# A change to a kernel

A Trainium2 kernel in raw Bass. Each change is traced through the code before it is run; then its result is given, and at the end why.

## The inputs

From the reference program:

~~~python
D_MODEL = 1024
BATCH = 1
SEQ = 1024
DEPTH = 1
DEC_BATCH = 8
DEC_SEQ = 1
PAST_LEN = 4096
PAGE_SIZE = 128
MLA_HEADS = 8
MLA_NOPE = 64
MLA_ROPE = 32
MLA_VDIM = 64
MLA_Q_RANK = 256
MLA_KV_RANK = 128
MLA_SCALE = (MLA_NOPE + MLA_ROPE) ** -0.5
ROPE_THETA = 10000.0
Q_BLOCK = 128
GLA_HEADS = 4
GLA_DK = 64
GLA_DV = 128
GLA_GATE_RANK = 16
GLA_TAU = 16.0
GLA_CHUNK = 64
MLA_WIDTH = MLA_HEADS * MLA_VDIM
GLA_WIDTH = GLA_HEADS * GLA_DV
MIX_WIDTH = MLA_WIDTH + GLA_WIDTH
IN_SPLITS = (MLA_Q_RANK, MLA_KV_RANK, MLA_ROPE, MLA_WIDTH, GLA_HEADS * GLA_DK, GLA_HEADS * GLA_DK, GLA_WIDTH, GLA_GATE_RANK, GLA_WIDTH)
IN_WIDTH = MLA_Q_RANK + MLA_KV_RANK + MLA_ROPE + MLA_WIDTH + 2 * GLA_HEADS * GLA_DK + GLA_WIDTH + GLA_GATE_RANK + GLA_WIDTH
DEEPNORM_ALPHA = (2 * DEPTH) ** 0.25
DEEPNORM_BETA = (8 * DEPTH) ** -0.25
NORM_EPS = 1e-6
kernel_name = "hybrid_mla_gla_deepnorm_adaln_step"
F32 = jnp.float32
~~~

The reference program's inputs, by name, type and shape:

~~~text
x_prompt: float32 [1, 1024, 1024]
x_sample: float32 [8, 1, 1024]
cache_kv_latent: float32 [1, 320, 128, 128]
cache_k_rope: float32 [1, 320, 128, 32]
state_gla: float32 [1, 8, 4, 64, 128]
page_table: int32 [8, 32]
c_prompt: float32 [1, 1024]
c_sample: float32 [8, 1024]
w_ada: float32 [1, 1024, 3072]
b_ada: float32 [1, 3072]
w_in: float32 [1, 1024, 2480]
q_norm_g: float32 [1, 256]
w_uq: float32 [1, 256, 768]
kv_norm_g: float32 [1, 128]
w_uk: float32 [1, 128, 8, 64]
w_uv: float32 [1, 128, 8, 64]
w_gate_up: float32 [1, 16, 256]
b_gate: float32 [1, 256]
gla_norm_g: float32 [1, 4, 128]
w_out: float32 [1, 1024, 1024]
ln_g: float32 [1, 1024]
ln_b: float32 [1, 1024]
~~~

## The kernel

This version passes the check below. Parts that the changes do not touch are left out, as marked.

~~~python
from contextlib import ExitStack
import numpy as np
import concourse.bass as bass
from concourse import mybir
F32 = mybir.dt.float32
F32R = mybir.dt.float32r
I32 = mybir.dt.int32
U8 = mybir.dt.uint8
ALU = mybir.AluOpType
ACT = mybir.ActivationFunctionType
AX_X = mybir.AxisListType.X
P = 128
D = 1024
SEQ = 1024
NB = 8
PAST, PAGE = 4096, 128
H, NOPE, ROPE, VD = 8, 64, 32, 64
QK = NOPE + ROPE
QR, KVR = 256, 128
GH, DK, DV, GR = 4, 64, 128, 16
W_CQ, W_CKV, W_KR, W_GM, W_GQ, W_GK, W_GV, W_GL, W_GG, W_END = (
# ... lines 22 to 24 left out
MLA_SCALE = float(QK) ** -0.5
GLA_SCALE = float(DK) ** -0.5
# ... lines 27 to 34 stand in the diff
SUBS = PAGE // ROWS
PAGES = P // SUBS
# ... lines 37 to 40 left out
CN = 8432
NEG = -1.0e30
LN_EXP_SET = 6
def shape_constants():
# ... lines 45 to 50 left out
    sums = np.zeros((P, LEVELS + 1, P), np.float32)
# ... lines 52 to 60 left out
    low = np.stack([m[32 * g:32 * g + 32, WIDE:, 32 * g:32 * g + 32] for g in range(4)]).reshape(P, -1)
# ... lines 62 to 68 left out
    c["rope"] = np.ascontiguousarray(
        t.reshape(T + 1, P, 2, ROPE).transpose(1, 0, 2, 3)).astype(np.float32)
    fold = np.zeros((P, 32), np.float32)
    for g in range(4):
        for b in range(NB):
# ... lines 74 to 84 stand in the diff
    c["own"] = own
    own8 = np.zeros((NB, NB), np.float32)
    own8[np.arange(NB), np.arange(NB)] = 1
# ... lines 88 to 90 left out
def hybrid_step(nc, a, o):
    with ExitStack() as ctx:
        def sb(name, shape, dt=F32):
            return ctx.enter_context(nc.sbuf_tensor("s_" + name, shape, dt))
        def sem(name):
            return ctx.enter_context(nc.semaphore(name))
        def in_turn(*uses):
            views = []
            for name, shape, dt in uses[:-1]:
# ... lines 100 to 109 stand in the diff
        KTh = kt_buf[0:QK, :].rearrange("p (h s) -> p h s", h=H)
        w_out = kt_buf[:].rearrange("p (k n) -> p k n", k=KT)
        mixT = act_buf
        ident = sb("ident", [P, P])
        after = sb("after", [P, P])
        future = sb("future", [P, P])
        N_PAIRS = (LEVELS - WIDE) * 32
# ... lines 117 to 119 left out
        rope = sb("rope", [P, T + 1, 2, ROPE])
        fold = sb("fold", [P, 32])
        own = sb("own", [P, NB, NB])
# ... lines 123 to 129 stand in the diff
        g_q = sb("g_q", [P, QR])
        g_kv = sb("g_kv", [P, KVR])
# ... lines 132 to 138 stand in the diff
        banks = ctx.enter_context(nc.psum_tensor("banks", [P, 8, 512], F32))
        taken = [0]
        def carve(n, *dims, rows=P, at=None, region=None):
            region = C if region is None else region
            start = taken[0] if at is None else at
            taken[0] = start + n
            v = region[0:rows, start:start + n]
            if len(dims) > 1:
                names = "abcd"[:len(dims)]
                v = v.rearrange(f"p ({' '.join(names)}) -> p {' '.join(names)}",
# ... lines 149 to 177 stand in the diff
        lnss = carve(2)
        rstd = carve(2)
# ... lines 180 to 198 left out
        S = carve(2 * DV, 2, DV)
        assert taken[0] <= CN, taken[0]
        act_flat = act_buf[:].rearrange("p k s -> p (k s)")
        taken[0] = 0
        sums = carve((LEVELS + 1) * P, region=act_flat)
# ... lines 204 to 206 left out
        taken[0] = 0
# ... lines 208 to 217 left out
        taken[0] = 0
# ... lines 219 to 239 left out
        taken[0] = LAST * LAT
# ... lines 241 to 244 left out
        taken[0] = 0
# ... lines 246 to 256 left out
        idx = ctx.enter_context(nc.sbuf_tensor("s_idx", [P, NSTEPS], I32))
        taken[0] = 0
        state = carve(NB * 2 * DV, NB, 2, DV, region=kt_buf)
        s_kz = carve(NB * 256, NB, 256, rows=NB, region=kt_buf)
        taken[0] = 0
        latT = [carve(4 * 512, 4, 512) for _ in range(2)]
        kroT = [carve(4 * P, 4, P) for _ in range(2)]
# ... lines 264 to 270 stand in the diff
        s_la = carve(256, rows=NB)
# ... lines 272 to 277 left out
        taken[0] = 0
        w_out_hi = carve(KT * D, KT, D, region=z_parts)
        m_hi, m_lo = ([carve(KT * P, KT, P, region=z_parts) for _ in range(2)] for _ in range(2))
        taken[0] = 0
# ... lines 282 to 292 left out
        assert taken[0] <= CN, taken[0]
# ... lines 294 to 301 stand in the diff
        chain_a = sem("chain_a")
        x_transposed = sem("x_transposed")
        x_copied = sem("x_copied")
        c_transposed = sem("c_transposed")
        ada_used = sem("ada_used")
        sproj_part = sem("sproj_part")
# ... lines 308 to 315 stand in the diff
        w_ready = sem("w_ready")
        proj_done = sem("proj_done")
        proj_copied = sem("proj_copied")
        sproj_done = sem("sproj_done")
        sproj_copied = sem("sproj_copied")
        silu_done = sem("silu_done")
# ... lines 322 to 355 left out
        sums_in = sem("sums_in")
# ... lines 357 to 441 left out
        def V(j, h):
            return z[:, j, W_GQ + VD * h:W_GQ + VD * h + VD]
        def gT(i):
# ... lines 445 to 450 stand in the diff
        def hold(eng):
            eng.sem_inc(held, 1)
        CONSTS = [
            (ident[:], a["c_ident"]), (after[:], a["c_after"]),
            (future[:], a["c_future"]), (pairs_f, a["c_pairs"]), (rope[:], a["c_rope"]),
# ... lines 456 to 462 stand in the diff
            (gain[:], a["gla_norm_g"].rearrange("h v -> v h")),
            (g_q[:], a["q_norm_g"].to_broadcast([P, QR])),
            (g_kv[:], a["kv_norm_g"].to_broadcast([P, KVR])),
# ... lines 466 to 511 stand in the diff
                sp.dma_start(o["kr_prompt"][0, 0, P * t:P * t + P, :], kr96[t % 2][:, NOPE:QK]).then_inc(kv_out[t % 2], 16)
                sp.wait_ge(a_copied, 3 * t + 3)
                sp.dma_start(KTh[NOPE:QK, 1:H, P * t:P * t + P],
                             KTh[NOPE:QK, 0:1, P * t:P * t + P].to_broadcast([ROPE, H - 1, P])).then_inc(kr_in, 16)
            sp.wait_ge(S_ready, 2 * T)
            st_p = o["st_prompt"][0, 0].rearrange("(hp par) d e -> par d hp e", par=2)
            for par in range(2):
                sp.dma_start(st_p[par], S[64 * par:64 * par + 64, :, :]).then_inc(S_out, 16)
# ... lines 520 to 547 left out
            with sp.Fori(0, T - 1, 1) as t:
# ... lines 549 to 551 left out
                sp.dma_start(o["y_prompt"][0, bass.ds(t * P, P), :], y_t).then_inc(y_out, 16)
# ... lines 553 to 557 left out
            for s_ in kv_out:
                sp.wait_ge(s_, 16 * T)
        @block.gpsimd
        def _(pool):
# ... lines 562 to 574 stand in the diff
                nc.gpsimd.memset(v, 0.0).then_inc(padded, 1)
            nc.gpsimd.memset(glT, 1.0).then_inc(padded, 1)
            nc.gpsimd.memset(S, 0.0).then_inc(padded, 1)
            nc.gpsimd.memset(attm, 0.0).then_inc(padded, 1)
# ... lines 579 to 595 left out
            def gather(n):
                at = bass.IndirectOffsetOnAxis(ap=idx[:, n:n + 1], axis=0)
# ... lines 598 to 614 left out
            def low_mixed(t, u):
                pool.wait_ge(h_hi_ready, t + (2 * KT + 1))
                hold(pool)
                nc.gpsimd.tensor_tensor(m_lo[u], mixT[:, :, bass.ds(t * P, P)], m_hi[u], ALU.subtract).then_inc(m_staged, 1)
            for t in range(2):
                low_mixed(t, t)
            with pool.Fori(1, T // 2, 1) as j:
                for u in range(2):
# ... lines 623 to 672 stand in the diff
            n_a = 0
            def rms(t):
                n0 = n_a
                nc.scalar.activation(junk[:, 0:QR], z[:, t, W_CQ:W_CKV], ACT.Square, accum_out=ss[:, 0:1]).then_inc(chain_a, 1)
                nc.scalar.activation(junk[:, QR:QR + KVR], z[:, t, W_CKV:W_KR], ACT.Square, accum_out=ss[:, 1:2]).then_inc(chain_a, 1)
                act.wait_ge(chain_a, n0 + 2)
                nc.scalar.activation(lnss[:, 0:1], ss[:, 0:1], ACT.Ln, bias=eps_t[:], scale=1.0 / QR).then_inc(chain_a, 1)
                nc.scalar.activation(lnss[:, 1:2], ss[:, 1:2], ACT.Ln, bias=eps_t[:], scale=1.0 / KVR).then_inc(chain_a, 1)
                act.wait_ge(chain_a, n0 + 4)
# ... lines 682 to 708 left out
            def soft(t):
                n0 = n_a
# ... lines 711 to 715 left out
            def decay(t, c):
                hp, half = c % 2, c // 2
# ... lines 718 to 739 left out
            def o_stats(t):
                n0 = n_a
# ... lines 742 to 797 left out
            for s in range(len(STEPS) + LAG):
                if s < len(STEPS):
# ... lines 800 to 807 left out
                    nc.scalar.activation(Pm[s % 3][:, 0:w], score_bank(s)[:, 0:w], ACT.Exp, bias=nmx[:, s % 4:s % 4 + 1],
                                         scale=MLA_SCALE, accum_out=rsum[:, s % 4:s % 4 + 1]).then_inc(p_ready, 1)
# ... lines 810 to 893 left out
            def deviation(t, rows):
                act.wait_ge(y_var, t + 1)
                nc.scalar.activation(lr[0:rows, 0:1], bag[0:rows, 1:2], ACT.Ln, bias=eps_t[0:rows], scale=1.0).then_inc(chain_a, 1)
                act.wait_ge(chain_a, t + (n_a + 11))
                nc.scalar.activation(lr[0:rows, 1:2], lr[0:rows, 0:1], ACT.Exp, scale=-0.5).then_inc(y_rstd, 1)
            deviation(0, NB)
            deviation(1, P)
            with act.Fori(0, T // 2 - 1, 1) as j:
                for u in range(2):
                    act.wait_ge(y_proj, j * 2 + (u + 3))
                    hold(act)
                    high_mixed(j * 2 + (u + 2), u)
                    deviation(j * 2 + (u + 2), P)
# ... lines 907 to 964 stand in the diff
            dve.wait_ge(padded, 8)
            dve.wait_ge(masks_ready, 1)
            def norm_rows(t):
                n0 = n_d
# ... lines 969 to 1053 left out
            for k in range(-2, T + 1):
# ... lines 1055 to 1058 left out
                if k + 2 < T:
                    n_d = gate_parts(k + 2)
                    n_d = norm_rows(k + 2)
# ... lines 1062 to 1223 left out
            nc.vector.tensor_tensor(selw, wt.unsqueeze(3).to_broadcast([P, NB, SPLITS, 32]),
                                    sel[:].unsqueeze(1).unsqueeze(1).to_broadcast([P, NB, SPLITS, 32]), ALU.mult).then_inc(f_dm, 1)
# ... lines 1226 to 1229 left out
            dve.wait_ge(chain_d, n_d)
# ... lines 1231 to 1233 left out
            nc.vector.tensor_copy(oT_lat, banks[:, 4, 0:256].rearrange("p (f x) -> p f x", f=2)).then_inc(f_dm, 1)
            dve.wait_ge(p_pe, PREP["v"])
# ... lines 1236 to 1242 stand in the diff
            def norm_out(t, rows, gate, bk):
                v = slice(0, rows)
                at = lambda c: t * 5 + (n_d + c)
# ... lines 1246 to 1249 left out
                nc.vector.scalar_tensor_tensor(out=r_t[v], in0=x_t[v], scalar=ALPHA, in1=r_t[v], op0=ALU.mult, op1=ALU.add).then_inc(chain_d, 1)
                dve.wait_ge(chain_d, at(1))
# ... lines 1252 to 1258 left out
                nc.vector.tensor_scalar(y_t[v], r_t[v], bag[v, 0:1], lr[v, 1:2], ALU.subtract, ALU.mult).then_inc(chain_d, 1)
                dve.wait_ge(chain_d, at(4))
                nc.vector.tensor_tensor(y_t[v], y_t[v], g_ln[v], ALU.mult).then_inc(chain_d, 1)
                dve.wait_ge(chain_d, at(5))
                nc.vector.tensor_tensor(y_t[v], y_t[v], b_ln[v], ALU.add).then_inc(y_ready, 1)
            norm_out(0, NB, gateS, 4)
            with dve.Fori(0, T // 2, 1) as j:
                for u in range(2):
                    norm_out(j * 2 + (u + 1), P, gateP, 2 * u)
# ... lines 1268 to 1348 stand in the diff
            pe.wait_ge(padded, 8)
            def latent_rows(t):
# ... lines 1351 to 1355 left out
                nc.tensor.transpose(banks[0:QK, 6, 384:512], kr96[t % 2], ident[:]).then_inc(a_transposed, 1)
# ... lines 1357 to 1380 left out
            def decays(t, c):
                hp, half = c % 2, c // 2
# ... lines 1383 to 1416 left out
            def far_products(t):
# ... lines 1418 to 1424 left out
                for hp in range(2):
                    for blk in range(2):
                        for par in range(2):
                            rows, c0, at = slice(64 * par, 64 * par + 64), P * hp + 64 * blk, 96 - 32 * blk
# ... lines 1429 to 1473 left out
            for k in range(-2, T + 1):
# ... lines 1475 to 1501 left out
                    gated_columns(k - 1)
# ... lines 1503 to 1508 stand in the diff
                hp = p % 4
# ... lines 1510 to 1721 left out
            last.then_inc(sproj_done, 1)
# ... lines 1723 to 1727 left out
            def project_out(t, u, first):
                pe.wait_ge(m_staged, t + 1)
                if not first:
# ... lines 1731 to 1737 stand in the diff
                        for n, (m_, w_) in enumerate(((m_hi, w_out_hi), (m_hi, w_out_lo), (m_lo, w_out_hi))):
                            last = nc.tensor.matmul(banks[:, 2 * u + q, :], m_[u][:, k, :], w_[:, k, 512 * q:512 * q + 512],
# ... lines 1740 to 1778 left out
~~~

## The check

Each version is built for the chip and then run in the instruction-level simulator with its race detector on. The run must end, and the outputs must be finite and agree with the reference within bounds. A version can fail by a data race, a semaphore race, a deadlock, NaN or inf, wrong values, a read of memory that it has not written, or a refusal by the build. The simulator fills memory that was never written with NaN and refuses most reads of bytes that still belong to an earlier tile. The race detector takes semaphore waits and drains, with what follows from them, as order. Queue order serves between TensorE's matmuls and transposes, except in the row-tile case below; on another engine it does not order a compute instruction's write after an earlier compute instruction's read, whatever the distance. It also counts as data races, when nothing orders them, two engines on one PSUM bank and 32-partition quadrant, reads included; two matmuls from different row tiles of one tiling mode into one bank and quadrant; and two Pool instructions in which different Q7 cores both read or both write the same 16 partitions, the cores being counted from each operand's start partition. A wait on an engine's compute instruction covers its earlier compute instructions. Most reads of SBUF or PSUM bytes last written under another tensor's name are refused, padding included.

## Change 1, to the kernel above

~~~diff
--- before.py
+++ after.py
@@ -27,8 +27,9 @@
 TAU = 16.0
 T = SEQ // P
 KT = D // P
-CH = 248
-NCH = W_END // CH
+EDGES = (0, 448, 956, 1462, W_GG, W_GG + 256, W_END)
+NCH = len(EDGES) - 1
+HALF = SEQ // 2
 LEVELS = 7
 WIDE = 2
 ROWS = 16
@@ -74,11 +75,12 @@
             fold[32 * g + b, b] = 1
     c["fold"] = fold
     c["sel"] = (r[:, None] % H == np.arange(32)[None, :] % H).astype(np.float32)
-    g1 = np.zeros((64, 2, P + 32), np.float32)
+    g1 = np.zeros((P, 2, P + 32), np.float32)
     for ch in range(2):
-        g1[32 * ch + NB, ch, :P] = 1
-        for b in range(NB):
-            g1[32 * ch + b, ch, P + b] = 1
+        for part in (0, 64):
+            g1[part + 32 * ch + NB, ch, :P] = 1
+            for b in range(NB):
+                g1[part + 32 * ch + b, ch, P + b] = 1
     c["pick"] = g1
     own = np.zeros((P, NB, NB), np.float32)
     own[:, np.arange(NB), np.arange(NB)] = 1
@@ -100,10 +102,13 @@
                 with nc.sbuf_tensor("s_" + name, shape, dt) as v:
                     views.append(v)
             return views + [sb(*uses[-1])]
-        z_parts, z = in_turn(("out_parts", [P, KT * D + 4 * KT * P], F32R), ("z", [P, T, W_END], F32))
-        x_buf, h_hi, w_out_lo, kt_buf = in_turn(("x", [P, KT * SEQ], F32), ("h_hi", [P, KT, SEQ], F32R),
-                                                ("w_out_lo", [P, KT, D], F32R), ("kt", [P, H * SEQ], F32))
-        hT, h_lo, act_buf = in_turn(("hT", [P, KT, SEQ], F32), ("h_lo", [P, KT, SEQ], F32R), ("mixT", [P, KT, SEQ], F32))
+        z_parts, z_r, z = in_turn(("out_parts", [P, KT * D + 4 * KT * P], F32R), ("z_r", [P, T, W_END], F32R),
+                                  ("z", [P, T, W_END], F32))
+        x_buf, h_b, w_out_lo, kt_buf = in_turn(("x", [P, KT * SEQ], F32), ("h_b", [P, 2, KT, HALF], F32R),
+                                               ("w_out_lo", [P, KT, D], F32R), ("kt", [P, H * SEQ], F32))
+        h_a, act_buf = in_turn(("h_a", [P, 2, KT, HALF], F32R), ("mixT", [P, KT, SEQ], F32))
+        h_hi = [h_a[:, 0], h_b[:, 0]]
+        h_lo = [h_a[:, 1], h_b[:, 1]]
         C_parts, C = in_turn(("w_parts", [P, CN], F32R), ("temps", [P, CN], F32))
         zs = sb("zs", [NB, W_END])
         x_all = x_buf[:].rearrange("p (t d) -> p t d", t=T)
@@ -123,7 +128,7 @@
         own8 = sb("own8", [NB, NB])
         sub = sb("sub", [P, 1])
         sel = sb("sel", [P, 32])
-        w_uq = sb("w_uq", [P, 2, H * QK])
+        F, w_uq = in_turn(("front", [P, 2 * H * QK], F32), ("w_uq", [P, 2, H * QK], F32))
         w_uk = sb("w_uk", [P, H * NOPE])
         w_uv = sb("w_uv", [P, H * VD])
         w_gu = sb("w_gu", [GR + 1, GH * DK])
@@ -132,7 +137,7 @@
         b_gt = sb("b_gt", [P, GH * DK])
         g_gla = sb("g_gla", [P, GH * DV])
         gain = sb("gain", [P, GH])
-        modB = sb("modB", [64, 512])
+        modB = sb("modB", [P, 512])
         hsT = sb("hsT", [P, KT, 32])
         eps_t = sb("eps_t", [P, 1])
         mixTs = hsT
@@ -149,29 +154,36 @@
                                 **{k: d for k, d in zip(names, dims)})
             return v
         z_flat = z[:].rearrange("p t n -> p (t n)")
-        NADA = 6
-        ada_ring = [z_flat[:, i * 3 * D:(i + 1) * 3 * D] for i in range(NADA)]
+        ada_ring = [z_flat[:, 2 * D * k:2 * D * k + 2 * D] for k in range(KT)]
+        ada_gate = z[:, :, W_END - D:W_END]
+        H0, L0 = EDGES[1], EDGES[1] + HALF
+        taken[0] = KT * 2 * D
+        c_in = carve(D, rows=9, region=z_flat)
+        modA = carve(512, region=z_flat)
         taken[0] = 0
-        c_in = carve(D, rows=9)
-        c_act = carve(D, rows=9)
-        cT = carve(KT * 32, KT, 32)
-        x_s = carve(D, rows=NB)
-        xsT = carve(KT * NB, KT, NB)
-        b_adaA = carve(512)
-        b_adaB = carve(512)
-        modA = carve(512)
-        shT = carve(KT)
-        scT = carve(KT)
-        shsT = carve(KT * NB, KT, NB)
-        scsT = carve(KT * NB, KT, NB)
-        hs_tmp = carve(KT * NB, KT, NB)
-        pairs_f = carve(N_PAIRS)
-        assert taken[0] <= CN
-        assert taken[0] <= CN - KT * CH
-        w_hi = [carve(KT * CH, KT, CH, at=i * KT * CH, region=C_parts) for i in (0, 2)]
-        w_raw, w_lo = ([carve(KT * CH, KT, CH, at=i, region=reg) for i in (CN - KT * CH, KT * CH)]
-                       for reg in (C, C_parts))
-        zs_part = carve(CH, at=6100)
+        zs_part = carve(512, region=F)
+        cT = carve(KT * 32, KT, 32, region=F)
+        xsT = carve(KT * NB, KT, NB, region=F)
+        shT = carve(KT, region=F)
+        scT = carve(KT, region=F)
+        shsT = carve(KT * NB, KT, NB, region=F)
+        scsT = carve(KT * NB, KT, NB, region=F)
+        hs_tmp = carve(KT * NB, KT, NB, region=F)
+        pairs_f = carve(N_PAIRS, region=F)
+        assert taken[0] <= 2 * H * QK
+        h_raw = [z[:, k, H0:L0] for k in range(KT)]
+        x_s = z[0:NB, T - 1, L0 + EDGES[1]:L0 + EDGES[1] + D]
+        assert taken[0] <= 2 * H * QK and KT * 2 * D + D + 512 <= (T - 1) * W_END + L0
+        def in_C(at, c, parts):
+            w = EDGES[c + 1] - EDGES[c]
+            return carve(KT * w, KT, w, at=at, region=C_parts if parts else C)
+        n4 = KT * (EDGES[5] - EDGES[4])
+        A, B = 0, CN - 2 * n4
+        w_hi = [in_C(A, 0, True), z_r[:, :, EDGES[4]:EDGES[4] + EDGES[2] - EDGES[1]], z_r[:, :, EDGES[3]:EDGES[3] + EDGES[3] - EDGES[2]],
+                z_r[:, :, EDGES[4]:EDGES[4] + EDGES[4] - EDGES[3]], in_C(A, 4, True), in_C(B, 5, True)]
+        w_raw, w_lo = ([in_C(B, 0, parts), in_C(B, 1, parts), in_C(A, 2, parts), in_C(B, 3, parts),
+                        in_C(A + n4, 4, parts), in_C(B + n4, 5, parts)] for parts in (False, True))
+        w_lo[0] = z_r[:, :, L0:L0 + EDGES[1]]
         taken[0] = 0
         junk = carve(512)
         ss = carve(2)
@@ -264,7 +276,7 @@
         sq4 = carve(H * 4 * ROPE, H, 4, ROPE, rows=NB)
         s_junk = carve(512, rows=NB)
         s_gl = s_junk
-        pick = carve(2 * (P + 32), 2, P + 32, rows=64)
+        pick = carve(2 * (P + 32), 2, P + 32)
         s_zg = carve(256, rows=NB)
         s_zn = carve(256, rows=NB)
         s_zm = carve(256, rows=NB)
@@ -294,8 +306,11 @@
         const_in = sem("const_in")
         held = sem("held")
         x_in = [sem(f"x_in{i}") for i in range(2)]
-        ada_in = [sem(f"ada_in{i}") for i in range(6)]
-        w_in_in = [sem(f"w_in_in{i}") for i in range(2)]
+        ada_in = [sem(f"ada_in{i}") for i in range(KT)]
+        gate_in = sem("gate_in")
+        gate_used = sem("gate_used")
+        uq_in = sem("uq_in")
+        w_in_in = [sem(f"w_in_in{i}") for i in range(NCH)]
         padded = sem("padded")
         masks_ready = sem("masks_ready")
         chain_d = sem("chain_d")
@@ -308,8 +323,9 @@
         mod_ready = sem("mod_ready")
         modT_done = sem("modT_done")
         hs_ready = sem("hs_ready")
-        hf_ready = sem("hf_ready")
-        hf2_ready = sem("hf2_ready")
+        modT_ready = sem("modT_ready")
+        evac_a = sem("evac_a")
+        evac_d = sem("evac_d")
         h_hi_ready = sem("h_hi_ready")
         h_ready = sem("h_ready")
         w_hi_ready = sem("w_hi_ready")
@@ -445,6 +461,15 @@
             return z[:, i, W_GM:W_GQ].rearrange("p (h s) -> p h s", h=4)
         def score_bank(s):
             return banks[:, 2 * (s % 2):2 * (s % 2) + 2, :].rearrange("p b n -> p (b n)")
+        BY_DVE = (0, 3, 6)
+        BY_ACT = tuple(k for k in range(KT) if k not in BY_DVE)
+        def x_bank(half, k):
+            return (k if k < 7 else 1) if half == 0 else 2 + k % 6
+        def w_parts_ready(c, k):
+            return k + 1 if c == 0 else KT + 2 * (c - 1) + k // 4 + 1
+        def brought(eng, half, k):
+            mine, signal = (BY_DVE, evac_d) if k in BY_DVE else (BY_ACT, evac_a)
+            eng.wait_ge(signal, half * len(mine) + mine.index(k) + 1)
         lat_rows = a["cache_kv_latent"].rearrange("n (s r) d -> (n s) (r d)", r=ROWS)
         kro_rows = a["cache_k_rope"].rearrange("n (s r) d -> (n s) (r d)", r=ROWS)
         block = ctx.enter_context(nc.Block())
@@ -456,7 +481,6 @@
             (near[:], a["c_near"]),
             (own[:], a["c_own"]), (own8[:], a["c_own8"]), (sub[:], a["c_sub"]),
             (sel[:], a["c_sel"]),
-            (w_uq[:], a["w_uq"].rearrange("(k p) n -> p k n", p=P)),
             (w_uk[:], a["w_uk"].rearrange("r h n -> r (h n)")),
             (w_uv[:], a["w_uv"].rearrange("r h n -> r (h n)")),
             (w_gu[0:GR, :], a["w_gate_up"]), (w_gu[GR:GR + 1, :], a["b_gate"]),
@@ -466,46 +490,50 @@
             (b_gt[:], a["b_gate"].to_broadcast([P, GH * DK])),
             (g_gla[:], a["gla_norm_g"].rearrange("h v -> (h v)").unsqueeze(0).to_broadcast([P, GH * DV])),
         ]
-        EARLY = [(fold[:], a["c_fold"]), (c_in[0:NB, :], a["c_sample"]), (c_in[NB:NB + 1, :], a["c_prompt"]),
-                 (x_s[:], a["x_sample"])]
+        EARLY = [(c_in[0:NB, :], a["c_sample"]), (c_in[NB:NB + 1, :], a["c_prompt"]),
+                 (x_s[:], a["x_sample"]), (fold[:], a["c_fold"])]
         for g in range(4):
-            EARLY.append((b_adaA[32 * g:32 * g + 32, :], a["b_ada"][:, 512 * g:512 * g + 512].to_broadcast([32, 512])))
+            EARLY.append((modA[32 * g:32 * g + 32, :], a["b_ada"][:, 512 * g:512 * g + 512].to_broadcast([32, 512])))
         for g in range(2):
-            EARLY.append((b_adaB[32 * g:32 * g + 32, :],
+            EARLY.append((modB[32 * g:32 * g + 32, :],
                           a["b_ada"][:, 2048 + 512 * g:2560 + 512 * g].to_broadcast([32, 512])))
         early_in = sem("early_in")
         ident_in = sem("ident_in")
         N_EARLY, N_CONST = 16 * len(EARLY), 16 * (len(CONSTS) - 1)
-        w_ada = a["w_ada"].rearrange("(k p) n -> k p n", p=P)
+        w_ada = a["w_ada"].rearrange("(k p) n -> p k n", p=P)
         w_in = a["w_in"].rearrange("(k p) n -> p k n", p=P)
         x_p = a["x_prompt"].rearrange("(t p) d -> p t d", p=P)
         @block.sync
         def _(sp):
             for s_ in FROM_ONE:
                 sp.sem_inc(s_, 1)
-            sp.dma_start(CONSTS[0][0], CONSTS[0][1]).then_inc(ident_in, 16)
-            for dst, src in EARLY:
-                sp.dma_start(dst, src).then_inc(early_in, 16)
+            def columns_in(c):
+                sp.dma_start(w_raw[c], w_in[:, :, EDGES[c]:EDGES[c + 1]]).then_inc(w_in_in[c], 16)
+            columns_in(0)
+            for k in range(KT):
+                sp.dma_start(ada_ring[k], w_ada[:, k, 0:2 * D]).then_inc(ada_in[k], 16)
             for half in range(2):
                 for t in range(half * 4, half * 4 + 4):
                     sp.dma_start(x_all[:, t, :], x_p[:, t, :]).then_inc(x_in[half], 16)
-            for k in range(KT):
-                if k >= NADA:
-                    sp.wait_ge(ada_used, k - NADA + 1)
-                sp.dma_start(ada_ring[k % NADA], w_ada[k]).then_inc(ada_in[k % NADA], 16)
-            for c in range(NCH):
-                if c == 1:
-                    sp.wait_ge(h_ready, 2 * KT)
-                    sp.wait_ge(masks_ready, 1)
-                if c >= 2:
-                    sp.wait_ge(proj_done, 8 * (c - 1))
-                sp.dma_start(w_raw[c % 2], w_in[:, :, CH * c:CH * c + CH]).then_inc(w_in_in[c % 2], 16)
-                if c == 0:
-                    with nc.allow_non_contiguous_dma(reason="gains by column"):
-                        for dst, src in CONSTS[1:]:
-                            sp.dma_start(dst, src).then_inc(const_in, 16)
+            sp.wait_ge(modT_done, 1)
+            sp.dma_start(ada_gate, w_ada[:, :, 2 * D:3 * D]).then_inc(gate_in, 16)
+            with nc.allow_non_contiguous_dma(reason="gains by column"):
+                for dst, src in CONSTS[1:]:
+                    sp.dma_start(dst, src).then_inc(const_in, 16)
+            sp.wait_ge(sproj_done, 1)
+            columns_in(1)
+            sp.wait_ge(proj_done, 8)
+            columns_in(2)
+            sp.wait_ge(proj_done, 16)
+            columns_in(3)
+            sp.wait_ge(proj_done, 24)
+            columns_in(4)
+            sp.wait_ge(proj_done, 32)
+            columns_in(5)
+            sp.wait_ge(proj_done, 8 * (NCH - 1) + T // 2)
+            sp.dma_start(sums, a["c_sums"]).then_inc(sums_in, 16)
             sp.wait_ge(proj_done, 8 * NCH)
-            sp.dma_start(sums, a["c_sums"]).then_inc(sums_in, 16)
+            sp.dma_start(w_uq[:], a["w_uq"].rearrange("(k p) n -> p k n", p=P)).then_inc(uq_in, 16)
             for t in range(T):
                 sp.wait_ge(normed, t + 1)
                 sp.dma_start(o["kv_prompt"][0, 0, P * t:P * t + P, :], ckvn[t % 2]).then_inc(kv_out[t % 2], 16)
@@ -562,13 +590,9 @@
             nc.gpsimd.memset(cT, 0.0).then_inc(padded, 1)
             nc.gpsimd.memset(hsT[:], 0.0).then_inc(padded, 1)
             nc.gpsimd.memset(eps_t[:], EPS).then_inc(padded, 1)
-            pool.wait_ge(hs_ready, 1)
-            for k in range(KT):
-                nc.gpsimd.tensor_scalar(hT[:, k, 512:], hT[:, k, 512:], scT[:, k:k + 1], shT[:, k:k + 1],
-                                        ALU.mult, ALU.add).then_inc(hf2_ready, 1)
             pool.wait_ge(const_in, N_CONST)
             nc.gpsimd.tensor_copy(masks[:], pairs_f).then_inc(masks_ready, 1)
-            pool.wait_ge(silu_done, 5)
+            pool.wait_ge(silu_done, 3)
             pool.wait_ge(proj_copied, T * NCH)
             pool.wait_ge(sproj_copied, NCH)
             for v in kr96:
@@ -623,50 +647,71 @@
                     low_mixed(j * 2 + u, u)
         @block.scalar
         def _(act):
+            act.dma_start(CONSTS[0][0], CONSTS[0][1]).then_inc(ident_in, 16)
+            for dst, src in EARLY:
+                act.dma_start(dst, src).then_inc(early_in, 16)
             act.wait_ge(early_in, N_EARLY)
-            nc.scalar.activation(c_act, c_in, ACT.Silu).then_inc(silu_done, 1)
-            def split_w(slot):
-                nc.scalar.activation(w_hi[slot], w_raw[slot], ACT.Copy).then_inc(w_hi_ready, 1)
-            act.wait_ge(c_transposed, 1)
-            act.wait_ge(w_in_in[0], 16)
+            nc.scalar.activation(c_in, c_in, ACT.Silu).then_inc(silu_done, 1)
+            def split_w(c):
+                act.wait_ge(w_in_in[c], 16)
+                for j in range(0, KT, 4):
+                    nc.scalar.activation(w_hi[c][:, j:j + 4, :], w_raw[c][:, j:j + 4, :], ACT.Copy).then_inc(w_hi_ready, 1)
             split_w(0)
-            for n in range(2 * KT):
-                k, half = n % KT, slice(512 * (n // KT), 512 * (n // KT) + 512)
-                if n < KT:
-                    act.wait_ge(hf_ready, n + 1)
-                else:
-                    act.wait_ge(hf2_ready, n - KT + 1)
-                nc.scalar.activation(h_hi[:, k, half], hT[:, k, half], ACT.Copy).then_inc(h_hi_ready, 1)
-            def copy_chunk(c, slot, arrived, func=ACT.Copy):
+            def bring(half, k):
+                act.wait_ge(x_transposed, 2 + KT * half + k)
+                if half == 1:
+                    act.wait_ge(h_ready, k + 1)
+                nc.scalar.activation(h_raw[k], banks[:, x_bank(half, k), :], ACT.Identity, bias=shT[:, k:k + 1],
+                                     scale=scT[:, k:k + 1]).then_inc(evac_a, 1)
+            def high(half, k):
+                brought(act, half, k)
+                nc.scalar.activation(h_hi[half][:, k, :], h_raw[k], ACT.Copy).then_inc(h_hi_ready, 1)
+            act.wait_ge(modT_ready, 2)
+            for half in range(2):
+                bring(half, 1)
+                high(half, 0)
+                bring(half, 2)
+                high(half, 1)
+                high(half, 2)
+                bring(half, 4)
+                high(half, 3)
+                bring(half, 5)
+                high(half, 4)
+                bring(half, 7)
+                for k in range(5, KT):
+                    high(half, k)
+            def copy_samples(c):
+                act.wait_ge(sproj_done, 2 * c + 2)
+                nc.scalar.activation(zs[:, EDGES[c]:EDGES[c + 1]], banks[0:NB, 7, 0:EDGES[c + 1] - EDGES[c]],
+                                     ACT.Silu if c >= NCH - 2 else ACT.Copy).then_inc(sproj_copied, 1)
+            def copy_chunk(c, func=ACT.Copy):
+                n = EDGES[c + 1] - EDGES[c]
                 for t in range(T):
                     act.wait_ge(proj_done, 8 * c + t + 1)
-                    hold(act)
-                    nc.scalar.activation(z[:, t, bass.ds(c * CH, CH)], banks[:, t % 6, 0:CH], func).then_inc(proj_copied, 1)
-                    if t == 2:
-                        act.wait_ge(sproj_done, 2 * c + 2)
-                        hold(act)
-                        nc.scalar.activation(zs[:, bass.ds(c * CH, CH)], banks[0:NB, 7, 0:CH], func).then_inc(sproj_copied, 1)
-                        if arrived is not None:
-                            act.wait_ge(w_in_in[1 - slot], arrived)
-                            split_w(1 - slot)
+                    nc.scalar.activation(z[:, t, EDGES[c]:EDGES[c + 1]], banks[:, t % 6, 0:n], func).then_inc(proj_copied, 1)
+                    if c + 1 < NCH and t == (3 if c == 0 else 2):
+                        split_w(c + 1)
+                    if c == 0 and t == 5:
+                        copy_samples(0)
+                    if c == 1 and t == 0:
+                        copy_samples(1)
+                    if 1 <= c < NCH - 1 and t == 5:
+                        copy_samples(c + 1)
             def silu(c0, c1, chunks):
                 act.wait_ge(proj_copied, T * chunks)
                 act.wait_ge(sproj_copied, chunks)
                 nc.scalar.activation(z[:, :, c0:c1], z[:, :, c0:c1], ACT.Silu).then_inc(silu_done, 1)
                 nc.scalar.activation(zs[:, c0:c1], zs[:, c0:c1], ACT.Silu).then_inc(silu_done, 1)
-            assert NCH % 2 == 0 and (NCH - 2) * CH >= W_GG > (NCH - 3) * CH >= W_GQ
-            copy_chunk(0, 0, 16)
-            with act.Fori(0, (NCH - 4) // 2, 1) as i:
-                for u in range(2):
-                    copy_chunk(i * 2 + (u + 1), 1 - u, i * 16 + 32)
-            silu(W_GM, W_GQ, NCH - 3)
-            for c in range(NCH - 3, NCH):
-                copy_chunk(c, c % 2, 16 * ((c + 1) // 2 + 1) if c + 1 < NCH else None,
-                           ACT.Silu if c >= NCH - 2 else ACT.Copy)
-            silu(W_GG, (NCH - 2) * CH, NCH - 2)
+            assert EDGES[2] >= W_GQ and W_GG == EDGES[4]
+            for c in range(3):
+                copy_chunk(c)
+            silu(W_GM, W_GQ, 3)
+            copy_chunk(3)
+            copy_chunk(4, ACT.Silu)
+            copy_chunk(5, ACT.Silu)
             act.wait_ge(proj_copied, T * NCH)
             act.wait_ge(sproj_copied, NCH)
-            act.wait_ge(silu_done, 5)
+            act.wait_ge(silu_done, 3)
             act.wait_ge(padded, 3)
             act.add_instruction(mybir.InstLoadActFuncSet(name=nc.get_next_instruction_name(), act_func_set_id=LN_EXP_SET,
                                                          ins=[], outs=[]))
@@ -907,58 +952,72 @@
             deviation(T, P)
         @block.vector
         def _(dve):
-            for n in range(2 * KT):
-                k, half = n // 2, n % 2
-                dve.wait_ge(x_transposed, n + 1)
-                nc.vector.tensor_copy(hT[:, k, 512 * half:512 * half + 512], banks[:, n % 4, :]).then_inc(x_copied, 1)
-            dve.wait_ge(x_transposed, 2 * KT + 1)
+            dve.wait_ge(x_transposed, 1)
             nc.vector.tensor_copy(xsT, banks[:, 4, 0:KT * NB].rearrange("p (k b) -> p k b", k=KT)).then_inc(x_copied, 1)
             dve.wait_ge(c_transposed, 1)
             dve.wait_ge(padded, 1)
             nc.vector.tensor_copy(cT[:, :, 0:9], banks[:, 5, 0:KT * 9].rearrange("p (k b) -> p k b", k=KT)).then_inc(x_copied, 1)
+            def low_w(c):
+                for j in range(2):
+                    dve.wait_ge(w_hi_ready, 2 * c + j + 1)
+                    part = slice(4 * j, 4 * j + 4)
+                    nc.vector.tensor_tensor(w_lo[c][:, part, :], w_raw[c][:, part, :], w_hi[c][:, part, :], ALU.subtract).then_inc(w_ready, 1)
+            for k in range(KT):
+                dve.wait_ge(w_hi_ready, k // 4 + 1)
+                dve.wait_ge(ada_used, min(KT, (k * W_END + L0 + EDGES[1] - 1) // (2 * D) + 1))
+                nc.vector.tensor_tensor(w_lo[0][:, k, :], w_raw[0][:, k, :], w_hi[0][:, k, :], ALU.subtract).then_inc(w_ready, 1)
             dve.wait_ge(ada_used, KT)
-            nc.vector.tensor_tensor(modA, banks[:, 6, :], b_adaA, ALU.add).then_inc(mod_ready, 1)
-            nc.vector.tensor_tensor(modB[:], banks[0:64, 7, :], b_adaB[0:64, :], ALU.add).then_inc(mod_ready, 1)
+            dve.wait_ge(early_in, N_EARLY)
+            nc.vector.tensor_tensor(modA, banks[:, 6, :], modA, ALU.add).then_inc(mod_ready, 1)
             dve.wait_ge(modT_done, 1)
-            mt = banks[:, 0, :].rearrange("p (s g r) -> p s g r", s=4, g=4)
+            mt = banks[:, 7, :].rearrange("p (s g r) -> p s g r", s=4, g=4)
             kv = lambda t_: t_.rearrange("p (g s) -> p g s", g=2)
-            nc.vector.tensor_copy(kv(shT), mt[:, :, 0:2, NB].rearrange("p s g -> p g s")).then_inc(chain_d, 1)
-            nc.vector.tensor_scalar(kv(scT), mt[:, :, 2:4, NB].rearrange("p s g -> p g s"), 1.0, None, ALU.add).then_inc(chain_d, 1)
-            for g in range(2):
-                nc.vector.tensor_copy(shsT[:, 4 * g:4 * g + 4, :], mt[:, :, g, 0:NB]).then_inc(chain_d, 1)
-                nc.vector.tensor_scalar(scsT[:, 4 * g:4 * g + 4, :], mt[:, :, 2 + g, 0:NB], 1.0, None, ALU.add).then_inc(chain_d, 1)
-            dve.wait_ge(chain_d, 6)
-            dve.wait_ge(x_copied, 2 * KT + 1)
-            nc.vector.tensor_tensor(hs_tmp, xsT, scsT, ALU.mult).then_inc(chain_d, 1)
-            dve.wait_ge(chain_d, 7)
-            dve.wait_ge(padded, 2)
-            nc.vector.tensor_tensor(hsT[:, :, 0:NB], hs_tmp, shsT, ALU.add).then_inc(hs_ready, 1)
-            def low_parts(n):
-                k, half = n % KT, slice(512 * (n // KT), 512 * (n // KT) + 512)
-                dve.wait_ge(h_hi_ready, n + 1)
-                if n >= KT:
-                    dve.wait_ge(hf2_ready, n - KT + 1)
-                nc.vector.tensor_tensor(h_lo[:, k, half], hT[:, k, half], h_hi[:, k, half], ALU.subtract).then_inc(h_ready, 1)
-            def fold_chunk(c, slot):
+            nc.vector.tensor_copy(kv(shT), mt[:, :, 0:2, NB].rearrange("p s g -> p g s")).then_inc(modT_ready, 1)
+            nc.vector.tensor_scalar(kv(scT), mt[:, :, 2:4, NB].rearrange("p s g -> p g s"), 1.0, None, ALU.add).then_inc(modT_ready, 1)
+            dve.wait_ge(modT_ready, 2)
+            def bring(half, k):
+                dve.wait_ge(x_transposed, 2 + KT * half + k)
+                if half == 1:
+                    dve.wait_ge(h_ready, k + 1)
+                    dve.wait_ge(h_hi_ready, k + 1)
+                nc.vector.tensor_scalar(h_raw[k], banks[:, x_bank(half, k), :], scT[:, k:k + 1], shT[:, k:k + 1],
+                                        ALU.mult, ALU.add).then_inc(evac_d, 1)
+            def low(half, k):
+                dve.wait_ge(h_hi_ready, KT * half + k + 1)
+                if half == 1:
+                    dve.wait_ge(x_transposed, 1 + 2 * KT)
+                nc.vector.tensor_tensor(h_lo[half][:, k, :], h_raw[k], h_hi[half][:, k, :], ALU.subtract).then_inc(h_ready, 1)
+            for half in range(2):
+                bring(half, 0)
+                if half == 0:
+                    for g in range(2):
+                        nc.vector.tensor_copy(shsT[:, 4 * g:4 * g + 4, :], mt[:, :, g, 0:NB]).then_inc(chain_d, 1)
+                        nc.vector.tensor_scalar(scsT[:, 4 * g:4 * g + 4, :], mt[:, :, 2 + g, 0:NB], 1.0, None, ALU.add).then_inc(chain_d, 1)
+                low(half, 0)
+                bring(half, 3)
+                low(half, 1)
+                low(half, 2)
+                bring(half, 6)
+                for k in range(3, KT):
+                    low(half, k)
+                if half == 0:
+                    dve.wait_ge(chain_d, 4)
+                    dve.wait_ge(x_copied, 1)
+                    nc.vector.tensor_tensor(hs_tmp, xsT, scsT, ALU.mult).then_inc(chain_d, 1)
+                    dve.wait_ge(chain_d, 5)
+                    dve.wait_ge(padded, 2)
+                    nc.vector.tensor_tensor(hsT[:, :, 0:NB], hs_tmp, shsT, ALU.add).then_inc(hs_ready, 1)
+            dve.wait_ge(gate_used, 1)
+            nc.vector.tensor_tensor(modB[0:64], banks[0:64, 7, :], modB[0:64], ALU.add).then_inc(mod_ready, 1)
+            nc.vector.tensor_copy(modB[64:P], banks[64:P, 7, :]).then_inc(mod_ready, 1)
+            for c in range(NCH):
+                n = EDGES[c + 1] - EDGES[c]
                 dve.wait_ge(sproj_done, 2 * c + 1)
-                nc.vector.tensor_copy(zs_part, banks[:, 6, 0:CH]).then_inc(sproj_part, 1)
-                dve.wait_ge(w_hi_ready, c + 1)
-                nc.vector.tensor_tensor(w_lo[slot], w_raw[slot], w_hi[slot], ALU.subtract).then_inc(w_ready, 1)
-            for n in range(KT):
-                nc.vector.tensor_scalar(hT[:, n, 0:512], hT[:, n, 0:512], scT[:, n:n + 1], shT[:, n:n + 1],
-                                        ALU.mult, ALU.add).then_inc(hf_ready, 1)
-                if n > 1:
-                    low_parts(n - 2)
-                if n == 4:
-                    fold_chunk(0, 0)
-            for n in range(KT - 2, 2 * KT):
-                low_parts(n)
-            with dve.Fori(0, (NCH - 2) // 2, 1) as i:
-                for u in range(2):
-                    fold_chunk(i * 2 + (u + 1), 1 - u)
-            fold_chunk(NCH - 1, 1)
-            n_d = 7
-            dve.wait_ge(silu_done, 5)
+                nc.vector.tensor_copy(zs_part[:, 0:n], banks[:, 6, 0:n]).then_inc(sproj_part, 1)
+                if c > 0:
+                    low_w(c)
+            n_d = 5
+            dve.wait_ge(silu_done, 3)
             dve.wait_ge(proj_copied, T * NCH)
             dve.wait_ge(sproj_copied, NCH)
             dve.wait_ge(const_in, N_CONST)
@@ -1236,7 +1295,7 @@
             nc.vector.tensor_tensor(mixTs[:, 0:4, 0:NB], banks[:, 1, 0:32].rearrange("p (k b) -> p k b", k=4), s_gmT, ALU.mult).then_inc(f_mix, 1)
             dve.wait_ge(sproj_done, 2 * NCH + 1)
             for k in range(KT):
-                dve.wait_ge(w_hi_ready, NCH + k + 1)
+                dve.wait_ge(w_hi_ready, 2 * NCH + k + 1)
                 nc.vector.tensor_tensor(w_out_lo[:, k, :], w_out[:, k, :], w_out_hi[:, k, :], ALU.subtract).then_inc(w_ready, 1)
             dve.wait_ge(ln_in, 32)
             dve.wait_ge(gate_bc, 5)
@@ -1268,81 +1327,109 @@
         @block.tensor
         def _(pe):
             pe.wait_ge(ident_in, 16)
-            for n in range(2 * KT):
-                k, half = n // 2, n % 2
-                if n < 2:
-                    pe.wait_ge(x_in[half], 64)
-                if n >= 4:
-                    pe.wait_ge(x_copied, n - 3)
-                for t in range(4):
-                    last = nc.tensor.transpose(banks[:, n % 4, P * t:P * t + P],
-                                               x_all[:, 4 * half + t, P * k:P * k + P], ident[:])
-                last.then_inc(x_transposed, 1)
             pe.wait_ge(early_in, N_EARLY)
             for k in range(KT):
                 last = nc.tensor.transpose(banks[:, 4, NB * k:NB * k + NB], x_s[:, P * k:P * k + P], ident[0:NB, 0:NB])
             last.then_inc(x_transposed, 1)
             pe.wait_ge(silu_done, 1)
             for k in range(KT):
-                last = nc.tensor.transpose(banks[:, 5, 9 * k:9 * k + 9], c_act[:, P * k:P * k + P], ident[0:9, 0:9])
+                last = nc.tensor.transpose(banks[:, 5, 9 * k:9 * k + 9], c_in[:, P * k:P * k + P], ident[0:9, 0:9])
             last.then_inc(c_transposed, 1)
-            pe.wait_ge(x_copied, 2 * KT + 2)
+            pe.wait_ge(x_copied, 2)
             for k in range(KT):
-                pe.wait_ge(ada_in[k % NADA], 16 * (k // NADA + 1))
-                for ch in range(6):
-                    g = ch % 4
-                    last = nc.tensor.matmul(banks[32 * g:32 * g + 32, 6 + ch // 4, :], cT[:, k, :],
-                                            ada_ring[k % NADA][:, 512 * ch:512 * ch + 512],
+                pe.wait_ge(ada_in[k], 16)
+                for ch in range(4):
+                    last = nc.tensor.matmul(banks[32 * ch:32 * ch + 32, 6, :], cT[:, k, :], ada_ring[k][:, 512 * ch:512 * ch + 512],
                                             start=(k == 0), stop=(k == KT - 1))
                 last.then_inc(ada_used, 1)
-            pe.wait_ge(mod_ready, 2)
+            pe.wait_ge(mod_ready, 1)
             for s_ in range(4):
-                last = nc.tensor.transpose(banks[:, 0, P * s_:P * s_ + P], modA[:, P * s_:P * s_ + P], ident[:])
+                last = nc.tensor.transpose(banks[:, 7, P * s_:P * s_ + P], modA[:, P * s_:P * s_ + P], ident[:])
             last.then_inc(modT_done, 1)
-            def samples_part(slot):
+            def rows_transposed(half, k):
+                if (half, k) == (0, 7):
+                    brought(pe, 0, 1)
+                if half == 1 and k >= 6:
+                    brought(pe, 1, k - 6)
+                for t in range(4):
+                    last = nc.tensor.transpose(banks[:, x_bank(half, k), P * t:P * t + P],
+                                               x_all[:, 4 * half + t, P * k:P * k + P], ident[:])
+                last.then_inc(x_transposed, 1)
+            def gate_columns():
+                pe.wait_ge(gate_in, 16)
+                brought(pe, 1, 5)
+                for kk in range(4):
+                    for par in range(2):
+                        for ch in range(2):
+                            g = 2 * par + ch
+                            last = nc.tensor.matmul(banks[32 * g:32 * g + 32, 7, :], cT[:, 2 * kk + par, :],
+                                                    ada_gate[:, 2 * kk + par, 512 * ch:512 * ch + 512], start=(kk == 0), stop=(kk == 3))
+                last.then_inc(gate_used, 1)
+            def samples_part(c):
+                if c == 0:
+                    pe.wait_ge(hs_ready, 1)
+                    brought(pe, 1, 4)
+                else:
+                    pe.wait_ge(w_in_in[c], 16)
+                    pe.wait_ge(sproj_part, c)
                 for kk in range(2):
                     for g in range(4):
-                        last = nc.tensor.matmul(banks[32 * g:32 * g + 32, 6, 0:CH], hsT[:, 4 * kk + g, :],
-                                                w_raw[slot][:, 4 * kk + g, :], start=(kk == 0), stop=(kk == 1))
+                        last = nc.tensor.matmul(banks[32 * g:32 * g + 32, 6, 0:EDGES[c + 1] - EDGES[c]], hsT[:, 4 * kk + g, :],
+                                                w_raw[c][:, 4 * kk + g, :], start=(kk == 0), stop=(kk == 1))
                 last.then_inc(sproj_done, 1)
-            def chunk(c, slot, peeled, arrived):
-                pe.wait_ge(w_ready, c + 1)
+            def samples_fold(c):
+                pe.wait_ge(sproj_part, c + 1)
+                if c == 0:
+                    pe.wait_ge(mod_ready, 3)
+                else:
+                    pe.wait_ge(sproj_copied, c)
+                n = EDGES[c + 1] - EDGES[c]
+                nc.tensor.matmul(banks[0:32, 7, 0:n], fold[:], zs_part[:, 0:n], start=True, stop=True).then_inc(sproj_done, 1)
+            def rows_projected(c, t):
+                half, n0 = t // 4, P * (t % 4)
+                if c == 0:
+                    if t in (2, 3):
+                        brought(pe, 1, t + 4)
+                    if t == 4:
+                        pe.wait_ge(h_ready, 2 * KT)
+                    if t >= 6:
+                        pe.wait_ge(proj_copied, t - 5)
+                elif t < 2:
+                    pe.wait_ge(proj_copied, 8 * c + t - 1)
+                elif t < 6:
+                    pe.wait_ge(proj_copied, 8 * c + t - 7)
+                else:
+                    pe.wait_ge(proj_copied, 8 * c + t - 5)
+                for k in range(KT):
+                    if t == 0:
+                        pe.wait_ge(w_ready, w_parts_ready(c, k))
+                    if c == 0 and t == 0:
+                        pe.wait_ge(h_ready, k + 1)
+                    for n, (h_, w_) in enumerate(((h_hi, w_hi), (h_hi, w_lo), (h_lo, w_hi))):
+                        last = nc.tensor.matmul(banks[:, t % 6, 0:EDGES[c + 1] - EDGES[c]], h_[half][:, k, n0:n0 + P], w_[c][:, k, :],
+                                                start=(k == 0 and n == 0), stop=(k == KT - 1 and n == 2))
+                last.then_inc(proj_done, 1)
+            pe.wait_ge(x_in[0], 64)
+            for k in range(KT):
+                rows_transposed(0, k)
+            for c in range(NCH):
                 for t in range(T):
-                    if peeled and t == T // 2:
-                        pe.wait_ge(h_ready, 2 * KT)
-                    if peeled:
-                        if t >= 6:
-                            pe.wait_ge(proj_copied, t - 5)
-                    elif t < 2:
-                        pe.wait_ge(proj_copied, 8 * c + t - 1)
-                    elif t < 6:
-                        pe.wait_ge(proj_copied, 8 * c + t - 7)
-                    else:
-                        pe.wait_ge(proj_copied, 8 * c + t - 5)
-                    for k in range(KT):
-                        if peeled and t == 0:
-                            pe.wait_ge(h_ready, k + 1)
-                        for n, (h_, w_) in enumerate(((h_hi, w_hi), (h_hi, w_lo), (h_lo, w_hi))):
-                            last = nc.tensor.matmul(banks[:, t % 6, 0:CH], h_[:, k, P * t:P * t + P],
-                                                    w_[slot][:, k, :], start=(k == 0 and n == 0),
-                                                    stop=(k == KT - 1 and n == 2))
-                    last.then_inc(proj_done, 1)
-                    if t == 0:
-                        pe.wait_ge(sproj_part, c + 1)
-                        if not peeled:
-                            pe.wait_ge(sproj_copied, c)
-                        nc.tensor.matmul(banks[0:32, 7, 0:CH], fold[:], zs_part, start=True, stop=True).then_inc(sproj_done, 1)
-                    if t == 2 and arrived is not None:
-                        pe.wait_ge(w_in_in[1 - slot], arrived)
-                        samples_part(1 - slot)
-            pe.wait_ge(hs_ready, 1)
-            pe.wait_ge(w_in_in[0], 16)
-            samples_part(0)
-            chunk(0, 0, True, 16)
-            with pe.Fori(0, (NCH - 2) // 2, 1) as i:
-                for u in range(2):
-                    chunk(i * 2 + (u + 1), 1 - u, False, i * 16 + 32)
-            chunk(NCH - 1, 1, False, None)
+                    rows_projected(c, t)
+                    if c == 0 and t == 0:
+                        pe.wait_ge(x_in[1], 64)
+                        pe.wait_ge(hs_ready, 1)
+                        for k in range(KT):
+                            rows_transposed(1, k)
+                    if c == 0 and t == 2:
+                        gate_columns()
+                    if c == 0 and t == 3:
+                        samples_part(0)
+                    if c == 0 and t == 4:
+                        samples_fold(0)
+                    if c + 1 < NCH and t == (5 if c == 0 else 2):
+                        samples_part(c + 1)
+                    if c + 1 < NCH and t == (7 if c == 0 else 4):
+                        samples_fold(c + 1)
             pe.wait_ge(proj_copied, T * NCH)
             pe.wait_ge(sproj_copied, NCH)
             pe.wait_ge(const_in, N_CONST)
@@ -1503,6 +1590,7 @@
                 if 0 <= k + 1 < T:
                     latent_values(k + 1)
             pe.wait_ge(e_ready, 5 * T)
+            pe.wait_ge(uq_in, 16)
             q_proj(0, 0)
             def products(p):
                 i = STEPS[2 * p][0]
@@ -1731,7 +1819,7 @@
                     pe.wait_ge(y_read, t + 1)
                 for k in range(KT):
                     if first and t == 0:
-                        pe.wait_ge(w_ready, NCH + k + 1)
+                        pe.wait_ge(w_ready, w_parts_ready(NCH - 1, KT - 1) + k + 1)
                         if k == KT // 2:
                             samples_sum()
                     for q in range(2):
~~~

### Trace

Step 1. Hunks in order.
- Constants: `EDGES = (0, 448, 956, 1462, 1968, 2224, 2480)`, NCH = 6.
- `c_pick` grows to 128 partitions, each `ch` row set repeated at +64.
- `in_turn`: z_parts/z_r/z; x/h_b/w_out_lo/kt; h_a/mixT. hT goes.
- `F, w_uq = in_turn(...)`: F now precedes w_uq in the same bytes.
- modB and pick widen to 128 partitions.
- Carves: the ring, c_in, modA, h_raw, x_s and ada_gate lie in z; small temporaries and `pairs_f` in F; weights in C and z_r.
- Semaphores: ada_in ×8, w_in_in ×6, gate_in, gate_used, uq_in, modT_ready, evac_a, evac_d.
- Helpers `x_bank`, `brought`, `w_parts_ready`; w_uq leaves CONSTS.
- Sync: new load order; the `masks_ready` wait disappears; w_uq load at the end.
- Pool: hT scaling gone; the masks copy stays.
- ACT, DVE and PE: new front end, sample folding and bank schedule.

Step 2. Spaces. F: 512 + 256 + 64 + 8 + 8 + 64 + 64 + 64 = 1040, then pairs_f with (7-2)·32 = 160, giving 1200 ≤ 2·8·96 = 1536. In z: 16384 + 1024 + 512 = 17920 ≤ 7·2480 + 960 = 18320. In C: n4 = 2048, B = 4336; chunk 1 ends at 4336 + 4064 = 8400 and chunk 5 at 8432 = CN. Both asserts hold.

Step 3. Does w_lo[0] overwrite ring data still being read? Row k of w_lo[0] ends at 2480k + 1408. The wait gives 1 for k=0, 2 for k=1, 7 for k=5 and 8 for k=6 (16287//2048 = 7). c_in starts at 16384, beyond row 6's end at 16288. Row 7 lies at 18320..18768, past modA. The `ada_used` wait suffices.

Step 4. Gate columns are z[:, :, 1456:2480]. They overlap ring slots, c_in and x_s. Sync waits `modT_done` 1, and PE issued the reads of all three before that transpose; the in-place Silu on c_in preceded PE's `silu_done` wait. Ordered.

Step 5. Is h_raw[k], columns 448:960, rewritten too early for half 1? ACT's bring waits `h_ready` k+1, and DVE's low(0,k) waited `h_hi_ready` k+1, so both readers are finished. DVE's own bring waits both. Row 7 shares modA columns 448..560; `modT_ready` follows the modA transposes.

Step 6. Half-1 buffers over x. h_hi[1] covers x rows t=0..3, and bring(1,1) waits `x_transposed` 11, above 9 when half 0 is complete. h_lo[1] covers rows t=4..7 and waits 17. Of half 1's evacuations PE needs only brought(1,0) and brought(1,1) to reach 17, and both precede low(1,0) without needing it. No cycle.

Step 7. Banks. Half 0 uses 0..6, then 1 for k=7 after brought(0,1). Half 1 uses 2..7, then 2 and 3 after brought(1,0) and (1,1). Its bank 7 was `mt`, read before `hs_ready`. Projection t=2 waits evac_d 6 for k=6; t=3 waits evac_a 10 for k=7; t=4 and 5 use banks 4 and 5, whose readers (k=2, 3) are earlier instructions on those engines. gate_columns waits k=5 for bank 7, samples_part(0) waits k=4 for bank 6, and samples_fold(0) waits `mod_ready` 3. Each gate quadrant gets its own start at kk=0; Trainium skill page "PSUM — Partial Sum Buffer" says the clear covers bank × written quadrants, so they do not disturb one another.

Step 8. Weight slots. w_lo[1] replaces w_raw[1] in place, with a PE read of w_raw[1] in between; DVE waits `sproj_done` 3 before low_w(1), which is that part. Load 2 at A waits proj_done 8, when w_hi[0] is dead. Load 3 waits 16, load 4 24, load 5 32; each slot's last reader is the chunk just ended. w_hi[1] at z_r 1968:2476 covers gate columns, and w_in_in[1] descends from sproj_done 1, after gate_columns. w_hi[3] waits for chunk 1's end. Chunk 2's z output stops at 1462, exactly where w_hi[2] begins. Chunk 3 overwrites w_hi[2] only after proj_done 25.

Step 9. Sample counts: part0 1, fold0 2, part1 3, fold1 4, part2 5. `copy_samples(c)` waits 2c+2. fold(2) at c=1, t=4 needs sproj_copied 2, given by ACT at c=1, t=0. No deadlock. silu_done totals 1+2 = 3, as awaited. sums is loaded at proj_done 44, when half 0 of h_a has its last use in chunk 5.

Step 10. F turning into w_uq. Load: `sp.wait_ge(proj_done, 8 * NCH)`, then the w_uq DMA over words 0..1536 of F. zs_part: fold(5) runs at c=4, t=4, before proj_done 48. cT, xsT, the shifts and scales are read by instructions that lead to the projections. Remaining is pairs_f, words 1040..1200. Its writer is a DMA in `CONSTS[1:]` with `const_in`; its reader is `nc.gpsimd.tensor_copy(masks[:], pairs_f).then_inc(masks_ready, 1)` after `pool.wait_ge(const_in, N_CONST)`. Does any path lead from these to proj_done 48?

Step 11. Waits of sync between the CONSTS loads and w_uq: sproj_done 1, proj_done 8, 16, 24, 32, 44, 48. None is const_in or masks_ready; the old `sp.wait_ge(masks_ready, 1)` was deleted. PE's waits up to the last chunk: ident, early, silu, x, ada, mod, h, w_ready, evac, gate, hs, w_in_in, proj_copied, sproj. Its const_in wait stands after the loop. DVE waits const_in and masks_ready only after all NCH folds. ACT waits neither in its printed projection code. Pool's `padded` increments 1 and 2, which DVE uses, precede Pool's const wait, so they order nothing after it. No path from Pool's copy exists.

Step 12. Could the shared issuing queue order the two DMAs? Trainium skill page "DMA: Bandwidth & Descriptors" says that same-queue DMAs are not ordered in completion; the completion semaphore must be waited on. So queue order alone does not order the pairs_f load and the w_uq load, both writes to words 1040..1200. Even with that put aside, Pool's read of pairs_f is unordered against the w_uq write. This is a data race, although the copy normally runs far earlier.

Step 13. modB and pick: bias is in rows 0..63 only, rows 64..127 hold the other K half, and the repeated pick rows sum them. The consuming matmul is left out, so it is not judged.

Step 14. Forecast: the schedule of banks and slots looks closed. The missing order between the masks copy of pairs_f and the w_uq load into the same F bytes is present on every schedule, and should be reported as a data race.

Verdict before the run: it fails with a data race (chance of passing: 9 in 100).

### Result

The version failed with a data race.

~~~text
RaceCondition: Single-core race (core 0)
WRITE(s_w_uq) without proper synchronization with prior op READ(s_front) which is Pool instruction #8, but this WRITE is only synchronized with Pool instructions through #6. The current op is SDMA packets on HWDGE queue of SP (qSPDynamicHW) engines 0,1,2,3,4,5,6,7,8,9,10,11,12,13,14,15 (#42 on engine 0).
Prior Instruction I-225 :  PL TensorCopy wait:S[const_in]>=288 out=[dt.uint8@s_pairs_set:[[160, 128], [1, 160]]] in=[dt.float32@s_front_set+1040:[[1536, 128], [1, 160]]]  update:S[masks_ready]++1
Current Instruction I-105 :  SP DMACopy wait:S[proj_done]>=48 out=[dt.float32@s_w_uq_set:[[1536, 128], [768, 2], [1, 768]]] in=[dt.float32@in_w_uq_set:[[768, 128], [98304, 2], [1, 768]]] queue=qSPDynamicHW mode=Copy oob_is_err=True cce_op=AluOpType.bypass single_packet=False ant_dge_precooked=True  update:S[uq_in]+=16
~~~

## Trying a fix

Steps 10 to 12 found it: Pool #8, `nc.gpsimd.tensor_copy(masks[:], pairs_f)`, reads words 1040..1200 of `s_front`, while SP's `w_uq` DMA overwrites them after `proj_done` 48, synchronized with Pool only through #6. `masks_ready` 1 covers both that read and, through `const_in` 288, the earlier load.

~~~diff
--- before.py
+++ after.py
@@ -534,4 +534,5 @@
             sp.dma_start(sums, a["c_sums"]).then_inc(sums_in, 16)
             sp.wait_ge(proj_done, 8 * NCH)
+            sp.wait_ge(masks_ready, 1)
             sp.dma_start(w_uq[:], a["w_uq"].rearrange("(k p) n -> p k n", p=P)).then_inc(uq_in, 16)
             for t in range(T):
~~~

The wait puts Pool's copy, and the loads that its `const_in` wait counts, before the overwrite of `F`. SP issues those loads much earlier and Pool's copy needs nothing from the `w_uq` load, so no cycle arises, and no count or space changes. The remaining risk is a fault hidden until now in the left-out later phases, such as a use of `w_uq` not covered by `uq_in`, or in the widened `pick` and `modB`. A pass is likely. Chance of passing: 84 in 100.

The patched version passed the check.

The run confirms that `sp.wait_ge(masks_ready, 1)` orders the w_uq load after Pool's read; the doubts about left-out later phases did not show in the check, and the patched version was not run on a chip. The patch cures the fault and keeps the whole change. It gives up only the freedom of the w_uq load to pass an unfinished masks copy. The same wait before `columns_in(1)` would also order it, but would hold back the chunk loads too.

## Why change 1 failed

The rule comes from the check's statement of what counts as order: an overwrite from another queue needs semaphore waits or drains, or what follows from them, to place it after the earlier read. Before the change, `pairs_f` lay in C, and `sp.wait_ge(masks_ready, 1)` before chunk 1's load held back its overwriting.

On a chip the code gives no order either. A Pool copy delayed past the projections would put w_uq values into the masks, though the usual gap is long (not run).

The trace in hindsight. The forecast was right. Steps 10 to 12 decided it, and for Pool's read they hold: step 10 found the shared bytes, step 11 the missing path, and step 12 the unordered read.

The pair of DMA writes in step 12 is not named by the message. In the patched version `masks_ready` covers the `pairs_f` load too, because it follows `const_in`. Step 13 rested on left-out lines and gave no judgement. The patched version's pass bears out steps 3 to 9 for the simulator only.

To carry over. When a buffer moves to bytes that a later load reuses and a wait is deleted with the old layout, check that the later load is still ordered, directly or through others, after the last reads and writes of each moved buffer, however long before it they normally run.
